# Reordering of the tail of the output-projection plan: router transposes, router matmuls, router softmax steps and squared sums across the tensor, scalar and vector engines

A Trainium2 kernel in raw Bass, reviewed for correctness before it was run.

## The reference

~~~python
import jax, jax.numpy as jnp
from jax import lax
import numpy as np
D_MODEL = 2048
BATCH = 1
SEQ = 512
DEPTH = 1
GRID_W = 64
CTX_LEN = 256
MLA_HEADS = 8
MLA_NOPE = 128
MLA_ROPE = 64
MLA_QK_DIM = MLA_NOPE + MLA_ROPE
MLA_V = 128
MLA_Q_RANK = 512
MLA_KV_RANK = 256
NA_HEADS = 8
NA_HEAD_DIM = 128
NA_KH = 8
NA_KW = 16
MLA_OUT = MLA_HEADS * MLA_V
NA_WIDTH = NA_HEADS * NA_HEAD_DIM
MIX_WIDTH = MLA_OUT + NA_WIDTH
IN_MLA = MLA_Q_RANK + MLA_KV_RANK + MLA_ROPE
IN_WIDTH = IN_MLA + 3 * NA_WIDTH
N_EXPERTS = 16
EC_CAPACITY_FACTOR = 2
D_EXPERT = 1024
ROPE_THETA = 10000.0
EPS = 1e-6
Q_BLOCK = 128
N_MOD = 6
MLA_SCALE = MLA_QK_DIM ** -0.5
NA_SCALE = NA_HEAD_DIM ** -0.5
kernel_name = "hybrid_mla_natten_ec_moe_dit"
def rms_norm(x, g):
    xf = x.astype(jnp.float32)
    y = xf * lax.rsqrt(jnp.mean(xf * xf, axis=-1, keepdims=True) + EPS)
    return (y * g.astype(jnp.float32)).astype(x.dtype)
def modulate(x, shift, scale):
    return x * (1 + scale) + shift
def axial_rope_tables(n_tokens):
    t = jnp.arange(n_tokens)
    row = (t // GRID_W).astype(jnp.float32)
    col = (t % GRID_W).astype(jnp.float32)
    n_freq = MLA_ROPE // 4
    inv = ROPE_THETA ** (-jnp.arange(n_freq, dtype=jnp.float32) / n_freq)
    ang = jnp.concatenate([row[:, None] * inv, col[:, None] * inv], axis=-1)
    return jnp.cos(ang), jnp.sin(ang)
def apply_rope(x, cos, sin):
    half = MLA_ROPE // 2
    c = cos[:, None, :].astype(x.dtype)
    s = sin[:, None, :].astype(x.dtype)
    x1, x2 = x[..., :half], x[..., half:]
    return jnp.concatenate([x1 * c - x2 * s, x1 * s + x2 * c], axis=-1)
def rope_tail(t, cos, sin):
    return jnp.concatenate([t[..., :MLA_NOPE], apply_rope(t[..., MLA_NOPE:], cos, sin)], axis=-1)
def mla_q(p, g_qa, w_qb, g_q, cos, sin):
    B, T, _ = p.shape
    cq = p[..., :MLA_Q_RANK]
    q = (rms_norm(cq, g_qa) @ w_qb).reshape(B, T, MLA_HEADS, MLA_QK_DIM)
    q = rms_norm(q, g_q)
    if cos is not None:
        q = rope_tail(q, cos, sin)
    return q
def mla_kv(p, g_kva, w_kvb, g_k, cos, sin):
    B, T, _ = p.shape
    ckv = p[..., MLA_Q_RANK:MLA_Q_RANK + MLA_KV_RANK]
    k_pe = p[..., MLA_Q_RANK + MLA_KV_RANK:IN_MLA]
    kv = (rms_norm(ckv, g_kva) @ w_kvb).reshape(B, T, MLA_HEADS, MLA_NOPE + MLA_V)
    k_nope, v = kv[..., :MLA_NOPE], kv[..., MLA_NOPE:]
    k_pe = jnp.broadcast_to(k_pe[:, :, None, :], (B, T, MLA_HEADS, MLA_ROPE))
    k = rms_norm(jnp.concatenate([k_nope, k_pe], axis=-1), g_k)
    if cos is not None:
        k = rope_tail(k, cos, sin)
    return k, v
def na_q(p, g_q):
    B, T, _ = p.shape
    q = p[..., IN_MLA:IN_MLA + NA_WIDTH].reshape(B, T, NA_HEADS, NA_HEAD_DIM)
    return rms_norm(q, g_q)
def na_kv(p, g_k):
    B, T, _ = p.shape
    k = p[..., IN_MLA + NA_WIDTH:IN_MLA + 2 * NA_WIDTH].reshape(B, T, NA_HEADS, NA_HEAD_DIM)
    v = p[..., IN_MLA + 2 * NA_WIDTH:IN_WIDTH].reshape(B, T, NA_HEADS, NA_HEAD_DIM)
    return rms_norm(k, g_k), v
def context_attn(q, k, v, scale):
    s = jnp.einsum('bqhd,bkhd->bhqk', q, k, preferred_element_type=jnp.float32) * scale
    p = jax.nn.softmax(s, axis=-1).astype(v.dtype)
    return jnp.einsum('bhqk,bkhd->bqhd', p, v)
def dense_attn_with_ctx(q, k, v, k_ctx, v_ctx, scale):
    B, T, H, Dk = q.shape
    Dv = v.shape[-1]
    nb = T // Q_BLOCK
    k_all = jnp.concatenate([k, k_ctx], axis=1)
    v_all = jnp.concatenate([v, v_ctx], axis=1)
    qb = q.reshape(B, nb, Q_BLOCK, H, Dk).transpose(1, 0, 2, 3, 4)
    def block(qi):
        s = jnp.einsum('bqhd,bkhd->bhqk', qi, k_all, preferred_element_type=jnp.float32) * scale
        p = jax.nn.softmax(s, axis=-1).astype(v_all.dtype)
        return jnp.einsum('bhqk,bkhd->bqhd', p, v_all)
    o = lax.map(block, qb)
    return o.transpose(1, 0, 2, 3, 4).reshape(B, T, H, Dv)
def neighbourhood_attn_with_ctx(q, k, v, k_ctx, v_ctx, rpb, rows):
    B, T, H, D = q.shape
    kh = min(NA_KH, rows)
    kw = NA_KW
    n_loc = kh * kw
    qg = q.reshape(B, rows, GRID_W, H, D)
    kg = k.reshape(B, rows, GRID_W, H, D)
    vg = v.reshape(B, rows, GRID_W, H, D)
    col = jnp.arange(GRID_W)
    col_start = jnp.clip(col - kw // 2, 0, GRID_W - kw)
    col_idx = col_start[:, None] + jnp.arange(kw)[None, :]
    col_off = col_idx - col[:, None] + (NA_KW - 1)
    def row_block(r):
        rs = jnp.clip(r - kh // 2, 0, rows - kh)
        qr = lax.dynamic_index_in_dim(qg, r, axis=1, keepdims=False)
        kband = lax.dynamic_slice_in_dim(kg, rs, kh, axis=1)
        vband = lax.dynamic_slice_in_dim(vg, rs, kh, axis=1)
        kwin = kband[:, :, col_idx]
        vwin = vband[:, :, col_idx]
        row_off = rs + jnp.arange(kh) - r + (NA_KH - 1)
        bias = rpb[:, row_off[None, :, None], col_off[:, None, :]]
        s_loc = jnp.einsum('bqhd,brqwhd->bhqrw', qr, kwin,
                           preferred_element_type=jnp.float32) * NA_SCALE
        s_loc = s_loc + bias[None].astype(jnp.float32)
        s_ctx = jnp.einsum('bqhd,bkhd->bhqk', qr, k_ctx,
                           preferred_element_type=jnp.float32) * NA_SCALE
        s = jnp.concatenate([s_loc.reshape(B, H, GRID_W, n_loc), s_ctx], axis=-1)
        p = jax.nn.softmax(s, axis=-1).astype(v.dtype)
        p_loc = p[..., :n_loc].reshape(B, H, GRID_W, kh, kw)
        p_ctx = p[..., n_loc:]
        return (jnp.einsum('bhqrw,brqwhd->bqhd', p_loc, vwin)
                + jnp.einsum('bhqk,bkhd->bqhd', p_ctx, v_ctx))
    o = lax.map(row_block, jnp.arange(rows))
    return o.transpose(1, 0, 2, 3, 4).reshape(B, T, H, D)
def merge_heads(o_mla, o_na, g_out_mla, g_out_na, w_out):
    B, T = o_mla.shape[:2]
    a = rms_norm(o_mla.reshape(B, T, MLA_OUT), g_out_mla)
    b = rms_norm(o_na.reshape(B, T, NA_WIDTH), g_out_na)
    return jnp.concatenate([a, b], axis=-1) @ w_out
def expert_choice_ffn(h, w_router, w_gate, w_up, w_down):
    B, T, D = h.shape
    cap = EC_CAPACITY_FACTOR * T // N_EXPERTS
    aff = jax.nn.softmax(jnp.einsum('btd,de->bte', h, w_router,
                                    preferred_element_type=jnp.float32), axis=-1)
    g, idx = lax.top_k(aff.transpose(0, 2, 1), cap)
    xs = jax.vmap(lambda hb, ib: hb[ib])(h, idx)
    a = jnp.einsum('becd,edf->becf', xs, w_gate)
    u = jnp.einsum('becd,edf->becf', xs, w_up)
    y = jnp.einsum('becf,efd->becd', jax.nn.silu(a) * u, w_down) * g[..., None].astype(h.dtype)
    return jax.vmap(lambda yb, ib: jnp.zeros((T, D), yb.dtype).at[ib.reshape(-1)].add(yb.reshape(-1, D)))(y, idx)
def setup_inputs(seed: int = 0) -> dict:
    key = jax.random.key(seed)
    ks = jax.random.split(key, 32)
    f32 = jnp.float32
    D = D_MODEL
    def nrm(k, shape, scale):
        return jax.random.normal(k, shape, f32) * scale
    def gain(k, shape):
        return 1.0 + 0.02 * jax.random.normal(k, shape, f32)
    return {
        "x": nrm(ks[0], (BATCH, SEQ, D), 1.0),
        "c": nrm(ks[1], (BATCH, D), 1.0),
        "ctx": nrm(ks[2], (BATCH, CTX_LEN, D), 1.0),
        "c_ctx": nrm(ks[3], (D,), 1.0),
        "w_mod": nrm(ks[4], (DEPTH, D, N_MOD * D), 0.5 * D ** -0.5),
        "b_mod": nrm(ks[5], (DEPTH, N_MOD * D), 0.01),
        "g_norm1": gain(ks[6], (DEPTH, D)),
        "w_in": nrm(ks[7], (DEPTH, D, IN_WIDTH), D ** -0.5),
        "g_qa": gain(ks[8], (DEPTH, MLA_Q_RANK)),
        "w_qb": nrm(ks[9], (DEPTH, MLA_Q_RANK, MLA_HEADS * MLA_QK_DIM), MLA_Q_RANK ** -0.5),
        "g_kva": gain(ks[10], (DEPTH, MLA_KV_RANK)),
        "w_kvb": nrm(ks[11], (DEPTH, MLA_KV_RANK, MLA_HEADS * (MLA_NOPE + MLA_V)), MLA_KV_RANK ** -0.5),
        "g_q_mla": gain(ks[12], (DEPTH, MLA_QK_DIM)),
        "g_k_mla": gain(ks[13], (DEPTH, MLA_QK_DIM)),
        "g_q_na": gain(ks[14], (DEPTH, NA_HEAD_DIM)),
        "g_k_na": gain(ks[15], (DEPTH, NA_HEAD_DIM)),
        "rpb_na": nrm(ks[16], (DEPTH, NA_HEADS, 2 * NA_KH - 1, 2 * NA_KW - 1), 0.1),
        "g_out_mla": gain(ks[17], (DEPTH, MLA_OUT)),
        "g_out_na": gain(ks[18], (DEPTH, NA_WIDTH)),
        "w_out": nrm(ks[19], (DEPTH, MIX_WIDTH, D), MIX_WIDTH ** -0.5),
        "g_norm2": gain(ks[20], (DEPTH, D)),
        "w_router": nrm(ks[21], (DEPTH, D, N_EXPERTS), D ** -0.5),
        "w_gate": nrm(ks[22], (DEPTH, N_EXPERTS, D, D_EXPERT), D ** -0.5),
        "w_up": nrm(ks[23], (DEPTH, N_EXPERTS, D, D_EXPERT), D ** -0.5),
        "w_down": nrm(ks[24], (DEPTH, N_EXPERTS, D_EXPERT, D), D_EXPERT ** -0.5),
    }
def reference(x, c, ctx, c_ctx, w_mod, b_mod, g_norm1, w_in, g_qa, w_qb, g_kva, w_kvb,
              g_q_mla, g_k_mla, g_q_na, g_k_na, rpb_na, g_out_mla, g_out_na, w_out,
              g_norm2, w_router, w_gate, w_up, w_down):
    B, T, D = x.shape
    rows = T // GRID_W
    cos, sin = axial_rope_tables(T)
    for l in range(DEPTH):
        last = l == DEPTH - 1
        mod_lat = (jax.nn.silu(c) @ w_mod[l] + b_mod[l]).reshape(B, N_MOD, 1, D)
        mod_ctx = (jax.nn.silu(c_ctx)[None] @ w_mod[l] + b_mod[l]).reshape(1, N_MOD, 1, D)
        h = modulate(rms_norm(x, g_norm1[l]), mod_lat[:, 0], mod_lat[:, 1])
        hc = modulate(rms_norm(ctx, g_norm1[l]), mod_ctx[:, 0], mod_ctx[:, 1])
        p_lat = h @ w_in[l]
        p_ctx = hc @ w_in[l]
        q_m = mla_q(p_lat, g_qa[l], w_qb[l], g_q_mla[l], cos, sin)
        k_m, v_m = mla_kv(p_lat, g_kva[l], w_kvb[l], g_k_mla[l], cos, sin)
        kc_m, vc_m = mla_kv(p_ctx, g_kva[l], w_kvb[l], g_k_mla[l], None, None)
        o_m = dense_attn_with_ctx(q_m, k_m, v_m, kc_m, vc_m, MLA_SCALE)
        q_n = na_q(p_lat, g_q_na[l])
        k_n, v_n = na_kv(p_lat, g_k_na[l])
        kc_n, vc_n = na_kv(p_ctx, g_k_na[l])
        o_n = neighbourhood_attn_with_ctx(q_n, k_n, v_n, kc_n, vc_n, rpb_na[l], rows)
        x = x + mod_lat[:, 2] * merge_heads(o_m, o_n, g_out_mla[l], g_out_na[l], w_out[l])
        if not last:
            oc_m = context_attn(mla_q(p_ctx, g_qa[l], w_qb[l], g_q_mla[l], None, None), kc_m, vc_m, MLA_SCALE)
            oc_n = context_attn(na_q(p_ctx, g_q_na[l]), kc_n, vc_n, NA_SCALE)
            ctx = ctx + mod_ctx[:, 2] * merge_heads(oc_m, oc_n, g_out_mla[l], g_out_na[l], w_out[l])
        h2 = modulate(rms_norm(x, g_norm2[l]), mod_lat[:, 3], mod_lat[:, 4])
        x = x + mod_lat[:, 5] * expert_choice_ffn(h2, w_router[l], w_gate[l], w_up[l], w_down[l])
        if not last:
            hc2 = modulate(rms_norm(ctx, g_norm2[l]), mod_ctx[:, 3], mod_ctx[:, 4])
            ctx = ctx + mod_ctx[:, 5] * expert_choice_ffn(hc2, w_router[l], w_gate[l], w_up[l], w_down[l])
    return x
_drawn_inputs = setup_inputs
def setup_inputs(seed=0):
    import zlib
    import numpy as np
    out = dict(_drawn_inputs(seed))
    spreads = {}
    factors = {'b_mod': 3.359,
     'g_norm1': 8.0,
     'g_qa': 8.0,
     'g_kva': 8.0,
     'g_q_mla': 8.0,
     'g_k_mla': 8.0,
     'g_q_na': 8.0,
     'g_k_na': 8.0,
     'rpb_na': 8.0,
     'g_out_mla': 8.0,
     'g_out_na': 8.0,
     'g_norm2': 8.0}
    for name, (base, spread) in spreads.items():
        noise = np.random.default_rng([zlib.crc32(name.encode()), seed]).standard_normal(out[name].shape)
        drawn = base * np.exp(spread * noise) if base else spread * noise
        out[name] = __import__('jax').numpy.asarray(drawn.astype(out[name].dtype))
    for name, factor in factors.items():
        out[name] = (out[name] * factor).astype(out[name].dtype)
    return out
~~~

## The kernel before

This version passed the check below.

Parts that the change does not touch are left out, as marked.

~~~python
from contextlib import ExitStack
import numpy as np
import concourse.bass as bass
from concourse import mybir
F32 = mybir.dt.float32
F32R = mybir.dt.float32r
U32 = mybir.dt.uint32
ALU = mybir.AluOpType
ACT = mybir.ActivationFunctionType
AX = mybir.AxisListType
P = 128
D = 2048
KD = D // P
SEQ = 512
CTX = 256
TOK = SEQ + CTX
LT = SEQ // P
AT = TOK // P
GRID_W = 64
ROWS = SEQ // GRID_W
HEADS = 8
NOPE = 128
ROPE = 64
QK = NOPE + ROPE
VD = 128
Q_RANK = 512
KV_RANK = 256
NA_D = 128
NA_KH = 8
NA_KW = 16
IN_MLA = Q_RANK + KV_RANK + ROPE
NA_W = HEADS * NA_D
N_EXP = 16
F_EXP = 1024
CAP = 2 * SEQ // N_EXP
EPS = 1e-6
MLA_SCALE = QK ** -0.5
NA_SCALE = NA_D ** -0.5
NB = 512
MODB = D // NB
NEG = -3.0e38
KF = F_EXP // P
PAIRS = N_EXP // 2
PRE = 10
PIECES = KD + KF
KV_N = IN_MLA - Q_RANK
KEYS_2 = TOK // 2
QKV_N = Q_RANK // P * QK + KV_RANK // P * (NOPE + VD)
SLOT_AT = [4, 5, 0, 1, 6, 7, 2, 3, 8, 12]
RING = 8
ACC_SLOTS = (9, 8)
ARENA_KB = 208
SLOT_OF_PIECE = [*range(PRE), *range(RING - 1), ACC_SLOTS[1], RING - 1]
SLOT_OF_PIECE += [n % RING for n in range(PAIRS * PIECES - len(SLOT_OF_PIECE))]
TWOS = range(41, 177)
SCRATCH = 2048
HALF = D // 2
assert ROWS == NA_KH and P % ROWS == 0
MOD_RING = 6
MOD_K = KD // (2 * MODB)
W_AHEAD = {0: 1, 2: 2, 4: 3}
HALO = NA_KW // 2 * ROWS
WIN = P + 2 * HALO
NA_KEYS = SEQ + 2 * HALO
NA_CHUNKS = NA_KEYS // P + CTX // P
UNITS = 2 * LT
KQ = 4
N_BLOCKS = 6
W_KV = 4
W_NA = 8
NW = W_NA + 4 * N_BLOCKS
# ... lines 72 to 78 left out
SLOTS = [(w, tile) for w in range(W_KV, NW) for tile in range(tiles_of(w))]
N_ACC = first_acc(NW - 1) + AT
Q_ACC = first_acc(W_NA)
K_ACC = first_acc(W_NA + 8)
V_ACC = first_acc(W_NA + 16)
LAST_OF = {t - LT: t for t in range(LT)}
# ... lines 85 to 87 left out
SLOT_OF = {n: s for s, n in LAST_OF.items()}
S_FROM, S_TO = -LT, len(SLOTS) + 5
ROTATE_LAG = 9
BLOCK_AT = [SLOTS.index((W_NA + 4 * b, 0)) for b in range(N_BLOCKS)]
# ... lines 92 to 95 left out
def turn_at(s, lag):
    for n in (acc_at(s, lag + 3), acc_at(s, lag + 5)):
        if n is not None and turn_lag(n) + lag == s - SLOT_OF[n]:
            return n
    return None
# ... lines 101 to 106 left out
MODS = 16
MOD_OPS = MODS * KD
MOD_LAG = 4
MOD_FIRST, MOD_LAST = 4, BLOCK_AT[5] - 6
# ... lines 111 to 122 left out
MOD_AT = mod_schedule()
MOD_SLOT = {j: s for s, js in MOD_AT.items() for j in js}
# ... lines 125 to 128 left out
MOD_GROUP = 4
GROUPS = MODS // MOD_GROUP
def group_is_row(q):
    return mod_is_row(MOD_GROUP * q)
def mod_sums_at(q):
    return sum(1 if group_is_row(i) else 2 for i in range(q + 1)) - (not group_is_row(q))
MOD_SUMS = mod_sums_at(GROUPS - 1)
def groups_ended(s, lag):
    return [q for q in range(GROUPS) if MOD_SLOT[KD * MOD_GROUP * (q + 1) - 1] + lag == s]
PROJ_A = {1: 1, 3: 4, 5: 7}
PROJ_B = {0: 0, 1: 2, 2: 3, 3: 5, 4: 6, 5: 8, 6: 9}
TURNS = {1: (0,), 2: (1, 2), 3: (3,), 4: (4, 5), 5: (6,), 6: (7, 8), 7: (9,)}
FIRST_A = {1: 0, 2: 2, 3: 4, 5: 7}
FIRST_B = {1: 1, 2: 3, 3: 5, 4: 6, 5: 8, 6: 9}
FIRST_TURNS = {2: (0, 1), 3: (2, 3), 4: (4, 5), 5: (6,), 6: (7, 8), 7: (9,)}
PREP = LT + AT
SPLITS = 4
NA_SPLIT = {3: 0, 4: 1, 5: 2}
NA_PASSES = range(1, HEADS - 2)
PADS = 4
EARLY = HEADS - 1
OUT_BLOCKS = 2 * MODB
def attention_plan():
    plan = []
    for h in range(HEADS):
        g = h + 1
        proj_a, proj_b, turns_at = (FIRST_A, FIRST_B, FIRST_TURNS) if h == 0 else (PROJ_A, PROJ_B, TURNS)
        for u in range(UNITS):
# ... lines 157 to 172 left out
            if n >= 1:
                plan.append(("turn", (n - 1) // UNITS, (n - 1) % UNITS))
            plan.append(("exp", h, u))
            if g < HEADS and u < 2:
                plan.append((("wkv_hi", "wkv_lo")[u], g, 0))
# ... lines 178 to 183 left out
            if 0 <= at <= SPLITS:
                plan += [("split_lo", 0, at - 1)] * (at > 0) + [("split_hi", 0, at)] * (at < SPLITS)
    h, last = HEADS - 1, UNITS - 1
    rest = [("early", n // EARLY, n % EARLY) for n in range(UNITS, 2 * EARLY)]
    plan += [("mix_low", h, last - 2), ("pv", h, last - 1)] + rest[0:2]
    plan += [("turn", h, last), ("out_turn", h, last - 1)] + rest[2:4]
    plan += [("pv", h, last), ("mix_low", h, last - 1)] + rest[4:]
    return plan + [("out_turn", h, last), ("mix_low", h, last)] + [(kind, 1, c) for c in range(SPLITS // 2) for kind in ("split_hi", "split_lo")]
PLAN = attention_plan()
def first_prep(s):
# ... lines 194 to 201 left out
    if at % 2 == 0 and at // 2 < PREP:
        steps.append(("proj", 0, at // 2))
    i = (at - 3) // 2
    if at >= 3 and at % 2 == 1 and i < PREP:
        steps += [("norm", 0, i)] * (i >= LT) + [("prep_turn", 0, i)]
    return steps
def out_depth(b):
    return KD // 2 if b < MODB else KD // 4
def out_unit(b, i):
    return 2 * b + i // 4 if b < MODB else b + MODB
def out_row(b, i):
    return i if b < MODB else HEADS + (b // MODB - 1) * (HEADS // 2) + i
LAST_TILES = [(2, 0), (2, 1), (3, 0), (2, 2), (3, 1), (2, 3), (3, 2), (3, 3)]
FINAL = [(nb, tile) for nb in range(MODB - 2) for tile in range(LT)] + LAST_TILES
ENDS = [(b, tile) for b in range(2 * MODB) for tile in range(LT)] + [(2 * MODB + nb, tile) for nb, tile in FINAL]
N_OUT = len(ENDS)
def end_of(b, tile):
    return ENDS.index((b, tile))
def final_of(nb, tile):
    return FINAL.index((nb, tile))
def out_steps():
    steps = [(0, 0, EARLY, 8), (0, 1, EARLY, 8), (0, 2, 0, 4), (0, 3, 0, 4), (0, 2, 4, 8), (0, 3, 4, 8)]
    steps += [(b, tile, 4 * c, 4 * c + 4) for b in range(1, MODB) for c in range(2) for tile in range(LT)]
    return steps + [(b, tile, 0, 4) for b in range(MODB, 3 * MODB - 2) for tile in range(LT)]
def out_plan():
    plan, due = [], []
    for at, (b, tile, lo, hi) in enumerate(out_steps()):
        plan.append(("project", b, tile, lo, hi))
        u = out_unit(b, lo)
        if b and tile < 2:
            plan.append(("split", u + 1, tile, 0, 0))
        elif u == 2 * OUT_BLOCKS - 3:
            plan.append(("split", u + 2, tile - 2, 0, 0))
        if b >= 2 * MODB:
            due += [(at + 1, "x1_turn", b - 2 * MODB, tile, 0, 0), (at + 2, "route", b - 2 * MODB, tile, 0, 0)]
        plan += [d[1:] for d in due if d[0] == at]
    after = {1: [d[1:] for d in due if d[0] == at + 1], 3: [d[1:] for d in due if d[0] > at + 1] + [("x1_turn", 2, 0, 0, 0)],
             5: [("route", 2, 0, 0, 0), ("x1_turn", 2, 1, 0, 0)], 7: [("route", 2, 1, 0, 0), ("x1_turn", 3, 0, 0, 0)],
             9: [("route", 3, 0, 0, 0), ("x1_turn", 2, 2, 0, 0)], 10: [("soft", 0, 0, 0, 0)],
             11: [("route", 2, 2, 0, 0), ("x1_turn", 3, 1, 0, 0)], 12: [("soft_end", 0, 0, 0, 0)],
             13: [("route", 3, 1, 0, 0), ("x1_turn", 2, 3, 0, 0)], 14: [("soft", 0, 1, 0, 0), ("aff", 0, 0, 0, 0)],
             15: [("route", 2, 3, 0, 0), ("x1_turn", 3, 2, 0, 0), ("squares", 0, 0, 0, 0), ("soft_end", 0, 1, 0, 0), ("route", 3, 2, 0, 0),
                  ("x1_turn", 3, 3, 0, 0), ("soft", 0, 2, 0, 0), ("aff", 0, 1, 0, 0), ("route", 3, 3, 0, 0), ("soft_end", 0, 2, 0, 0)]}
    for i, (nb, tile) in enumerate(LAST_TILES):
        for half in range(2):
            plan.append(("project", 2 * MODB + nb, tile, 2 * half, 2 * half + 2))
            plan += after.get(2 * i + half, [])
    return plan
OUT_PLAN = out_plan()
class Arena:
    def __init__(self, tensor):
        self.tensor = tensor
    def take(self, at, *dims):
        at = int(at)
        n = int(np.prod(dims))
        flat = self.tensor[:, at:at + n]
        if len(dims) == 1:
            return flat
        names = "abc"[:len(dims)]
        sizes = dict(zip(names[1:], dims[1:]))
        return flat.rearrange(f"p ({' '.join(names)}) -> p {' '.join(names)}", **sizes)
def build_layer(nc, t, out):
    ctx = ExitStack()
    with ctx:
        def sb(name, shape, dt=F32):
            return ctx.enter_context(nc.sbuf_tensor(name, shape, dt))
        def ps(name, shape):
            return ctx.enter_context(nc.psum_tensor(name, shape, F32))
        def sem(name):
            return ctx.enter_context(nc.semaphore(name))
        def dram(name, shape):
            return nc.dram_tensor(name, shape, F32, kind="Internal").ap()
        modrow_d = dram("modrow_d", (1, D))
        qT_d = dram("qT_d", (HEADS, NA_D, SEQ))
        kT_d = dram("kT_d", (HEADS, NA_D, TOK))
        v_d = dram("v_d", (TOK, NA_W))
        x1_d = [dram(f"x1_d{i}", (SEQ, HALF)) for i in range(2)]
        K = 256
        arena = Arena(sb("arena", [P, ARENA_KB * K]))
        arena_at = nc.sbuf_base - 4 * ARENA_KB * K
        def own(name, at, *dims, dt=F32R):
            return nc.alloc_sbuf_tensor_at(name, [P, *dims], dt, offset=arena_at + 4 * int(at))[:]
# ... lines 284 to 434 left out
        SM = ps("SM", [P, 1024])
        SN = ps("SN", [P, 512])
        TM = ps("TM", [P, 1024])
        TN = ps("TN", [P, 512])
        MJ = ps("MJ", [P, 512])
        TR = ps("TR", [P, 512])
# ... lines 441 to 448 left out
        SM_KEYS = SM[:].rearrange("p (a b) -> p a b", b=NB)[:, :, 0:KEYS_2]
        MODBANK, RSTD_BANK = (POOL6[4], POOL6[5]), POOL6[3]
        AFF = [POOL6[0], POOL6[1]]
        LOGITS = [a[:, 256:256 + N_EXP] for a in AFF]
        LEAD = (TM[:, 0:SEQ], TN[:])
        O = (TM[:, 768:768 + VD], TN[:, 0:VD])
        OT = (TM[:, 896:896 + P], TN[:, P:2 * P])
# ... lines 456 to 488 left out
        res_in, router_in = sem("res_in"), sem("router_in")
        y_full, y_free, x1_add = sem("y_full"), sem("y_free"), sem("x1_add")
        route_set, few_full, few_set = sem("route_set"), sem("few_full"), sem("few_set")
        xt_full, xt_free, lg_part, lg_take, lg_full = (sem(n) for n in ("xt_full", "xt_free", "lg_part", "lg_take", "lg_full"))
# ... lines 493 to 496 left out
        LEAD_FROM = 2
        RANKED = LEAD_FROM + LT + 2 * LT
        REST_FROM = RANKED + 1
        ALL_FROM = LEAD_FROM + LT
# ... lines 501 to 557 left out
        LAST_SUM = (SM[:, 0:NB], SM[:, NB:2 * NB], SN[:], TN[:])
        block = ctx.enter_context(nc.Block())
        @block.sync
        def _(sp):
# ... lines 562 to 668 left out
            def store_x1(nb, u):
                cols = slice(nb * NB, (nb + 1) * NB)
                sp.wait_ge(x1_add, end_of(2 * MODB + nb, LT - 1) + 1)
                sp.wait_ge(wr_in[u % 3], wo_count(u))
                for tile in range(LT):
# ... lines 674 to 685 left out
            store_x1(0, 2 * OUT_BLOCKS - 1)
            sp.wait_ge(y_full, end_of(3 * MODB - 3, LT - 1) + 1)
            moe_load(1)
            store_x1(1, 2 * OUT_BLOCKS - 1)
            sp.wait_ge(y_full, end_of(3 * MODB - 2, LT - 1) + 1)
            store_x1(2, 2 * OUT_BLOCKS - 1)
            moe_load(4)
            sp.wait_ge(y_full, N_OUT)
            for n in (0, 7):
                moe_load(n)
            sp.wait_ge(x1_add, N_OUT)
            sp.wait_ge(lg_part, LT * MODB)
            moe_load(PRE - 2)
# ... lines 699 to 714 left out
        def _(pe):
# ... lines 716 to 724 left out
            def mod_columns(pos):
# ... lines 726 to 732 left out
                mm.then_inc(ma_col, 1)
            def three_passes(dst, k, tile, w, j, n, first, last):
                rows = slice(tile * P, (tile + 1) * P)
                cols = slice(j * n, (j + 1) * n)
                pe.matmul(dst, h_hi[:, k, rows], w_hi[w % 2][:, cols], start=first, stop=False)
                pe.matmul(dst, h_hi[:, k, rows], w_lo[w % 3][:, cols], start=False, stop=False)
                return pe.matmul(dst, h_lo[:, k, rows], w_hi[w % 2][:, cols], start=False, stop=last)
            def qa_step(k):
                kq, j = k // 4, k % 4
# ... lines 742 to 846 left out
            for s in range(S_FROM, S_TO):
# ... lines 848 to 868 left out
                n = turn_at(s, 0)
                if n is not None and n < V_ACC:
                    turn(n)
                for q in groups_ended(s, MOD_LAG):
                    combine(q)
                for q in groups_ended(s, MOD_LAG + 4):
                    if not group_is_row(q):
                        turn_sums(q)
                for kind, g, i in first_prep(s):
# ... lines 878 to 953 left out
            def project(p, tile, steps):
                n, depth = end_of(p, tile), out_depth(p)
                if steps[0] == 0:
                    if n >= N_OUT - 4:
# ... lines 958 to 994 left out
            def turn_x1(nb, tile):
                r = final_of(nb, tile)
                pe.wait_ge(x1_add, end_of(2 * MODB + nb, tile) + 1)
                if r:
                    pe.wait_ge(xt_free, r)
# ... lines 1000 to 1004 left out
                mm.then_inc(xt_full, 1)
            def route(nb, tile):
                r = final_of(nb, tile)
                pe.wait_ge(xt_free, r + 1)
                if r == 0:
# ... lines 1010 to 1015 left out
            def join_logits(tile):
                pe.wait_ge(lg_take, tile + 1)
                pe.wait_ge(y_free, N_OUT - 8)
                if tile >= 2:
                    pe.wait_ge(lg_step, 3 * (tile - 2) + 1)
                    pe.wait_ge(at_free, tile - 1)
                pe.matmul(LOGITS[tile % 2], lgT[:, tile % 2, :], sel[:], start=True, stop=True).then_inc(lg_full, 1)
            def keep_clock(n):
                for i in range(n):
                    pe.matmul(TM[:, NB:NB + P], ident[:], ones[:], start=True, stop=True)
            def shift_part():
                pe.wait_ge(router_in, 32)
                pe.wait_ge(route_set, 2)
                pe.wait_ge(y_free, 1)
                for k in range(KD):
                    mm = pe.matmul(MJ[0:1, 128:128 + N_EXP], shift2[:, k:k + 1], w_router[:, k, :], start=(k == 0), stop=(k == KD - 1))
                mm.then_inc(few_full, 1)
            def spread_shift():
                pe.wait_ge(few_set, 1)
                pe.matmul(MJ[:, 160:160 + N_EXP], ones[0:1, :], lbrow[:], start=True, stop=True).then_inc(few_full, 1)
            def turn_aff(tile):
                pe.wait_ge(lg_aff, tile + 1)
                pe.wait_ge(y_free, N_OUT - 8)
                if tile >= 2:
                    pe.wait_ge(at_free, tile - 1)
                pe.transpose(AFF[tile % 2][0:N_EXP, 0:P], probs_r[:, tile, 0:N_EXP], ident[:]).then_inc(at_full, 1)
            for kind, a, tile, lo, hi in OUT_PLAN:
                if kind == "project":
                    project(a, tile, range(lo, hi))
                    if (a, tile, lo) == (1, 0, 0):
                        shift_part()
                    if (a, tile, lo) == (1, 1, 0):
                        spread_shift()
                elif kind == "soft":
                    join_logits(tile)
                elif kind == "aff":
                    turn_aff(tile)
                elif kind == "x1_turn":
                    if (a, tile) == (MODB - 1, LT - 1):
                        pe.wait_ge(y_free, N_OUT - 1)
                        keep_clock(2)
                    turn_x1(a, tile)
                elif kind == "route":
                    if (a, tile) == (MODB - 1, LT - 1):
                        keep_clock(2)
                    route(a, tile)
            def spread_lead(tile):
                pe.wait_ge(few_set, LEAD_FROM + tile + 1)
                if tile == 0:
                    pe.wait_ge(y_free, N_OUT)
                for e in range(2):
                    mm = pe.transpose(LEAD[e][:, tile * P:(tile + 1) * P], lead_p[:, tile, e:e + 1].broadcast_to([P, P]), ident[:])
                mm.then_inc(few_full, 1)
            def turn_picked():
                pe.wait_ge(few_set, REST_FROM + 1)
                for tile in range(LT):
                    mm = pe.transpose(SN[:, tile * N_EXP:(tile + 1) * N_EXP], picked[:, tile * P:(tile + 1) * P], ident[0:N_EXP, 0:N_EXP])
                mm.then_inc(few_full, 1)
            def count_picked():
                pe.wait_ge(few_set, REST_FROM + 2)
                flat = picked_t[:].rearrange("p a b -> p (a b)")
                for i in range(LT):
                    mm = pe.matmul(TN[:, i * N_EXP:LT * N_EXP], ones[:] if i else tri[:], flat[:, 0:(LT - i) * N_EXP],
                                   start=(i == 0), stop=(i == LT - 1))
                mm.then_inc(few_full, 1)
            join_logits(LT - 1)
            spread_lead(0)
            spread_lead(1)
            turn_aff(LT - 2)
            spread_lead(2)
            keep_clock(4)
            spread_lead(3)
            turn_aff(LT - 1)
            keep_clock(28)
            def gather_first(k):
                if k == 0:
                    pe.wait_ge(member_set, 1)
                if k in (0, 4):
                    pe.wait_ge(x1_scaled, LT * (k // 4 + 1))
                if k >= 2:
# ... lines 1096 to 1161 left out
            GU = [SM[:, 0:512], SM[:, 512:1024], TM[:, 0:512], TM[:, 512:1024]]
# ... lines 1163 to 1190 left out
            def turn_act(pair, more):
                if pair == 0:
                    pe.wait_ge(idx_set, 3)
                if not more:
                    pe.wait_ge(gate2_set, MODB)
                for q in range(2):
# ... lines 1197 to 1218 left out
            for pair in range(PAIRS):
                more = pair + 1 < PAIRS
                for k in range(KD):
# ... lines 1222 to 1236 left out
                    if pair and k in (1, 2):
                        spread(pair - 1, 3, 2 * k - 2, 2 * k)
                    if not more and k in (4, 6, 8, 10):
                        spread_gate2(k // 2 - 2)
                    if k == (12 if pair else 14):
# ... lines 1242 to 1261 left out
        def _(sc):
# ... lines 1263 to 1284 left out
            for pos in range(2 * MODB):
# ... lines 1286 to 1290 left out
                if pos % 2 == 0:
                    high(pos // 2 + 1)
            def squares(n):
                if n:
                    sc.wait_ge(ss_done, n)
# ... lines 1296 to 1305 left out
                else:
                    for i in range(4):
                        last = sc.activation(junk_b[:, i * P:(i + 1) * P], bank(n)[:, i * P:(i + 1) * P], ACT.Square,
                                             accum_out=n_ss[:, 4 * (n % 2) + i:4 * (n % 2) + i + 1])
                    last.then_inc(ss_done, 1)
            def take_v(n):
                j = n - Q_ACC
# ... lines 1313 to 1318 left out
            def turned(n):
                sc.wait_ge(tq_full, n + 1)
                if n < LT:
                    for i in range(4):
                        last = sc.activation(cqT[:, i, n * P:(n + 1) * P], TR[:, i * P:(i + 1) * P], ACT.Copy, scale=gqa[:, i:i + 1])
                    last.then_inc(tq_free, 1)
                elif n < Q_ACC:
                    tile = n - LT
                    for i in range(2):
                        last = sc.activation(ckvT[:, i, tile * P:(tile + 1) * P], TR[:, i * P:(i + 1) * P], ACT.Copy, scale=gkva[:, i:i + 1])
                    last.then_inc(tq_free, 1)
                else:
                    j = n - Q_ACC
# ... lines 1332 to 1369 left out
            for s in range(S_FROM, S_TO):
# ... lines 1371 to 1374 left out
                n = acc_at(s, 1)
                if n is not None and n < V_ACC:
                    squares(n)
                elif n is not None:
                    take_v(n)
                n = turn_at(s, 1)
                if n is not None and n < V_ACC:
                    turned(n)
                for q in groups_ended(s, MOD_LAG + 2):
# ... lines 1384 to 1423 left out
                sc.activation(o_sb[:, n % 2, :], O[group], ACT.Copy, scale=one).then_inc(o_set, 1)
                sc.wait_ge(o_set, n + 1)
                if n:
                    sc.wait_ge(o_free, n)
                sc.activation(junk_c, o_sb[:, n % 2, :], ACT.Square,
                              accum_out=o_ss[:, LT * group + tile, h:h + 1]).then_inc(o_free, 1)
            def high_out(h, u):
                n, tile = UNITS * h + u, u // 2
                k = (u % 2) * HEADS + h
                sc.wait_ge(ot_full, n + 1)
                sc.activation(mix_hi[k][:, tile * P:(tile + 1) * P], OT[u % 2], ACT.Copy, scale=gout[:, k:k + 1]).then_inc(mix_high, 1)
            def high_w_out(u, c):
                two = slice(2 * c, 2 * c + 2)
                if c == 0:
                    sc.wait_ge(wr_in[u % 3], wo_count(u))
                    if u >= 3:
                        wait_unit(sc, u - 3)
                sc.activation(wo_hi[u % 3][:, two, :], wo_raw[u % 3][:, two, :], ACT.Copy).then_inc(wo_high, 1)
            for kind, h, i in PLAN:
                if kind == "proj":
                    square_prep(h, i)
                elif kind == "wkv_hi":
                    high_wkv(h)
                elif kind == "exp":
                    softmax_exp(h, i)
                elif kind == "turn":
                    take_turned(h, i)
                elif kind == "pv":
                    take_out(h, i)
                elif kind == "out_turn":
                    high_out(h, i)
                elif kind == "split_hi":
                    high_w_out(2 * h + i // 2, i % 2)
            def router_exp(tile):
                one = slice(tile % 2, tile % 2 + 1)
                sc.wait_ge(lg_step, 3 * tile + 3)
                sc.activation(probs_r[:, tile, 0:N_EXP], logits[:, tile, :], ACT.Exp, bias=r_nmx[:, one],
                              accum_out=r_sum[:, one]).then_inc(lg_exp, 1)
            def take_x1(nb, tile):
                r = final_of(nb, tile)
                sc.wait_ge(xt_full, r + 1)
                if r >= 2:
                    sc.wait_ge(lg_part, r - 1)
                sc.copy(x1T[r % 2], TR[:].rearrange("p (a b) -> p a b", b=P)).then_inc(xt_free, 1)
                if (nb, tile) == (MODB - 1, LT - 1):
                    return
                if r:
                    sc.wait_ge(e_sqd, r)
                sc.activation(junk_d, x1[:, tile, nb * NB:(nb + 1) * NB], ACT.Square,
                              accum_out=e_ss[:, tile, nb:nb + 1]).then_inc(e_sqd, 1)
            for kind, a, tile, lo, hi in OUT_PLAN:
                if kind == "split":
                    high_w_out(a, tile)
                elif kind == "x1_turn":
                    take_x1(a, tile)
                elif kind == "soft_end":
                    router_exp(tile)
                if (kind, a) == ("route", MODB - 1):
                    sc.wait_ge(x1_add, end_of(3 * MODB - 1, tile) + 1)
                    sc.dma_start(x1_block(MODB - 1, tile), x1[:, tile, D - NB:D]).then_inc(rows_out, 16)
            router_exp(LT - 1)
            sc.wait_ge(x1_out, 16 * LT * (MODB - 1))
            sc.wait_ge(e_rsd, 2 * LT)
            for nb in range(MODB):
                if nb == MODB - 1:
                    sc.wait_ge(rows_out, 16 + 16 * LT)
                cols = slice(nb * NB, (nb + 1) * NB)
                for tile in range(LT):
                    sc.activation(x1[:, tile, cols], x1[:, tile, cols], ACT.Copy, scale=e_rs[:, tile:tile + 1]).then_inc(x1_scaled, 1)
            sc.wait_ge(rows_0_in, 16)
            sc.activation(rows_0, rows_0, ACT.Copy, scale=rows_rs[0]).then_inc(rows_set, 1)
            def high_rows(pair, b):
                sc.wait_ge(y_done, 4 * pair + b + 1)
                sc.copy(y_hi[b % 2], y_sb[b % 2]).then_inc(y_high, 1)
            for pair in range(PAIRS):
                if pair:
                    high_rows(pair - 1, 3)
                if pair == 0:
                    sc.wait_ge(rows_1_in, 32)
                    sc.activation(rows_1, rows_1, ACT.Copy, scale=rows_rs[1]).then_inc(rows_set, 1)
                if pair == PAIRS - 1:
                    for j in range(MODB):
                        sc.wait_ge(sum_gated, 2 * LT * (j + 1))
                        sc.copy(gate2_b[:, j * NB:(j + 1) * NB], (SN, TN)[j % 2][:]).then_inc(gate2_set, 1)
                sc.wait_ge(mt_full, pair + 1)
                sc.copy(memberT, MJ[:]).then_inc(mt_set, 1)
                sc.wait_ge(blocks_done, 2 * pair + 1)
                if pair:
                    sc.wait_ge(at2_full, 2 * pair)
                for b in range(2):
                    sc.activation(act_on[pair][:, b * NB:(b + 1) * NB], SM[:, b * NB:(b + 1) * NB], ACT.Silu).then_inc(silu_done, 1)
                for b in range(3):
                    high_rows(pair, b)
        @block.gpsimd
        def _(po):
# ... lines 1519 to 1595 left out
            for s in range(S_FROM, S_TO):
                n = acc_at(s, 1)
                if n is not None and n < V_ACC:
                    roots(n)
                n = acc_at(s, ROTATE_LAG)
                if n is not None and LT <= n < 2 * LT:
                    rotate_key(n - LT)
                if s == BLOCK_AT[5] - 1:
# ... lines 1604 to 1646 left out
        def _(ve):
# ... lines 1648 to 1687 left out
            HALVES = ((0, SEQ), (SEQ, TOK))
# ... lines 1689 to 1829 left out
            for s in range(S_FROM, S_TO):
# ... lines 1831 to 1834 left out
                n = acc_at(s, 2)
                if n is not None and n < V_ACC:
                    normed(n)
                if s == BLOCK_AT[5] - 1:
# ... lines 1839 to 1843 left out
                for q in groups_ended(s, MOD_LAG + 5):
                    if not group_is_row(q):
                        take_turned_sums(q)
                for kind, g, i in first_prep(s):
# ... lines 1848 to 1927 left out
            def residual(p, tile):
                n, group, nb = end_of(p, tile), min(p // MODB, 1), p % MODB
                cols = slice(nb * NB, (nb + 1) * NB)
                ve.wait_ge(y_full, n + 1)
                if n >= 2:
                    ve.wait_ge(x1_add, n - 1)
                ve.scalar_tensor_tensor(gated[n % 2], y_bank(n), g_rs[:, LT * group + tile:LT * group + tile + 1], gate1_b[:, cols],
                                        ALU.mult, ALU.mult).then_inc(y_free, 1)
                ve.wait_ge(y_free, n + 1)
                ve.tensor_tensor(x1[:, tile, cols], x1[:, tile, cols], gated[n % 2], ALU.add).then_inc(x1_add, 1)
            def take_logits(tile):
                ve.wait_ge(lg_part, final_of(MODB - 1, tile) + 1)
                if tile >= 2:
                    ve.wait_ge(lg_full, tile - 1)
                ve.tensor_copy(lgT[:, tile % 2, :], MJ[:, tile * P:(tile + 1) * P]).then_inc(lg_take, 1)
            def soft(tile):
                a = tile % 2
                one = slice(a, a + 1)
# ... lines 1946 to 1950 left out
                ve.tensor_reduce(r_mx[:, one], logits[:, tile, :], AX.X, ALU.max).then_inc(lg_step, 1)
                ve.wait_ge(lg_step, 3 * tile + 2)
                ve.tensor_scalar(r_nmx[:, one], r_mx[:, one], -1.0, None, ALU.mult).then_inc(lg_step, 1)
            def soft_end(tile):
                a = tile % 2
                one, p = slice(a, a + 1), probs_r[:, tile, 0:N_EXP]
                ve.wait_ge(lg_exp, tile + 1)
                ve.reciprocal(r_inv[:, one], r_sum[:, one]).then_inc(lg_rec, 1)
                ve.wait_ge(lg_rec, tile + 1)
                ve.tensor_scalar(lead_p[:, tile, :], probs_r[:, tile, 0:2], r_inv[:, one], 2.0 ** 60, ALU.mult, ALU.mult).then_inc(few_set, 1)
                ve.wait_ge(few_set, LEAD_FROM + tile + 1)
                ve.tensor_scalar(p, p, r_inv[:, one], None, ALU.mult).then_inc(lg_aff, 1)
            def take_aff(tile):
                n = P // ROWS
                ve.wait_ge(at_full, tile + 1)
                dst = affT[0:N_EXP, :].rearrange("e (r c) -> e c r", c=GRID_W)[:, n * tile:n * tile + n, :]
                ve.tensor_copy(dst, AFF[tile % 2][0:N_EXP, 0:P].rearrange("e (c r) -> e c r", r=ROWS)).then_inc(at_free, 1)
            def last_squares():
                last = x1[:, LT - 1, D - NB:D]
                ve.wait_ge(x1_add, N_OUT)
                ve.wait_ge(e_sqd, LT * MODB - 1)
                ve.tensor_tensor_reduce(junk_d, last, last, 1.0, 0.0, ALU.mult, ALU.add,
                                        e_ss[:, LT - 1, MODB - 1:MODB]).then_inc(e_sqd, 1)
            def square_sum(tile):
                ve.wait_ge(e_sqd, final_of(MODB - 1, tile) + 1)
                ve.tensor_reduce(e_sum[:, tile:tile + 1], e_ss[:, tile, :], AX.X, ALU.add).then_inc(e_sumd, 1)
            for kind, a, tile, lo, hi in OUT_PLAN:
                if kind == "split":
                    low_w_out(a, tile)
                elif kind == "project":
                    if hi == out_depth(a):
                        residual(a, tile)
                    if (a, tile, lo) == (1, 0, 0):
                        ve.wait_ge(few_full, 1)
                        ve.tensor_copy(lbrow[:], MJ[0:1, 128:128 + N_EXP]).then_inc(few_set, 1)
                    if (a, tile, lo) == (1, 1, 0):
                        ve.wait_ge(few_full, 2)
                        ve.tensor_copy(lbias[:], MJ[:, 160:160 + N_EXP]).then_inc(few_set, 1)
                elif kind == "squares":
                    last_squares()
                elif kind == "soft":
                    if tile == 0:
                        ve.wait_ge(few_set, 2)
                    soft(tile)
                elif kind == "soft_end":
                    soft_end(tile)
                elif kind == "aff":
                    take_aff(tile)
                elif kind == "route" and a == MODB - 1:
                    take_logits(tile)
                    if tile < LT - 1:
                        square_sum(tile)
                    if tile == LT - 2:
                        square_sum(LT - 1)
            soft(LT - 1)
            take_aff(LT - 2)
            soft_end(LT - 1)
            ve.wait_ge(router_in, 48)
            for e in range(2):
                for tile in range(LT):
                    n = LT * e + tile
                    if n == 0:
                        ve.wait_ge(few_full, LEAD_FROM + LT)
                    if n >= 2:
                        ve.wait_ge(few_set, LEAD_FROM + LT + n - 1)
                    ve.scalar_tensor_tensor(junk_lead[n % 2], LEAD[e], lead_p[:, tile, e:e + 1], lead_mask[:, tile, :], ALU.subtract, ALU.is_gt,
                                            accum_out=lead_rank[:, tile, e:e + 1]).then_inc(few_set, 1)
                    if (e, tile) == (0, 0):
                        take_aff(LT - 1)
            ve.wait_ge(few_set, RANKED)
            ve.tensor_scalar(lead_slot, lead_rank, 1.0, None, ALU.add).then_inc(few_set, 1)
            ve.wait_ge(few_set, REST_FROM)
            scores_e = affT[0:N_EXP, :]
            def top_eight(r):
                eight = slice(8 * r, 8 * r + 8)
                if r == 0:
                    ve.wait_ge(at_free, LT)
                else:
                    ve.wait_ge(top_step, 2 * r)
                ve.max(topv[:, eight], scores_e).then_inc(top_step, 1)
                ve.wait_ge(top_step, 2 * r + 1)
                ve.match_replace(scores_e, topv[:, eight], scores_e, -1.0).then_inc(top_step, 1)
            def pick():
                ve.wait_ge(top_step, 2 * CAP // 8)
                ve.tensor_scalar(picked.rearrange("e (c r) -> e c r", r=ROWS), scores_e.rearrange("e (r c) -> e c r", c=GRID_W), -1.0, None,
                                 ALU.is_equal).then_inc(few_set, 1)
            def take_picked():
                ve.wait_ge(few_full, ALL_FROM + 1)
                ve.tensor_copy(picked_t[:], SN[:, 0:LT * N_EXP].rearrange("p (a b) -> p a b", b=N_EXP)).then_inc(few_set, 1)
            def take_slots():
                ve.wait_ge(few_full, ALL_FROM + 2)
                ve.wait_ge(few_set, REST_FROM + 2)
                ve.tensor_tensor(slot_t[:], TN[:, 0:LT * N_EXP].rearrange("p (a b) -> p a b", b=N_EXP), picked_t[:],
# ... lines 2044 to 2141 left out
            for pair in range(PAIRS):
                more = pair + 1 < PAIRS
                if pair:
                    accumulate(pair - 1, 3, 0, LT)
                if not more:
                    for j in range(MODB):
                        gate_sum(j)
# ... lines 2149 to 2161 left out
                if more:
                    for q in range(2 if pair else 4):
                        take_xsT(pair + 1, q)
                if not more:
                    ve.wait_ge(gate2_set, MODB)
                    ve.wait_ge(sum_gated, 2 * 16)
# ... lines 2168 to 2190 left out
CONST_SIZES = (("ident", P), ("slot_no", CAP), ("token_no", 2 * LT), ("cos2", LT * ROPE), ("sin2", LT * ROPE), ("sel", N_EXP), ("g1", KD), ("g2", KD), ("gqa", Q_RANK // P),
               ("gkva", KV_RANK // P), ("gq_b", QK), ("gkt_b", ROPE), ("gk_nope", 1), ("gq_nope", 1), ("gqn", 1), ("gkn", 1), ("gout", KD),
               ("bcol", 2 * KD), ("bcol2", 2 * KD))
CONSTS = sum(n for _, n in CONST_SIZES)
CONSTS_KEPT = P + CAP + 2 * LT
CONST_AT = {}
for _name, _n in CONST_SIZES:
    CONST_AT[_name] = (sum(n for _, n in CONST_SIZES[:len(CONST_AT)]), _n)
COLUMN_ORDER = np.arange(SEQ).reshape(ROWS, GRID_W).T.reshape(-1)
def shape_constants():
# ... lines 2201 to 2208 left out
    return {
# ... lines 2210 to 2213 left out
        "slot_no": np.tile(np.arange(1, CAP + 1, dtype=np.float32), (P, 1)),
# ... lines 2215 to 2234 left out
def laid_out(inputs):
# ... lines 2236 to 2240 left out
    consts = shape_constants() | {
        "g1": columns(g["g_norm1"]), "g2": columns(g["g_norm2"]), "gqa": columns(g["g_qa"]), "gkva": columns(g["g_kva"]),
        "gq_b": np.tile(g["g_q_mla"], (P, 1)), "gkt_b": np.tile(g["g_k_mla"][NOPE:], (P, 1)),
# ... lines 2244 to 2277 left out
def kernel(**inputs):
# ... lines 2279 to 2282 left out
    t = {k: nc.dram_tensor(f"in_{k}", a.shape, mybir.dt.from_np(a.dtype), kind="ExternalInput").ap() for k, a in arrays.items()}
    out = nc.dram_tensor("out_x", (1, SEQ, D), F32, kind="ExternalOutput").ap()
# ... lines 2285 to 2288 left out
~~~

## The change

The change shortens the path from the last output-projection tiles to the router's affinities. It gives the router's exponential its own plan entry. The router work of tiles (2,3) and (3,2) moves between the two halves of the last projection, and the squares of the last column block run before the transposed copy on the scalar engine. The vector engine forms the last two squared sums as soon as their inputs exist, and a few more filler matmuls keep the tensor engine's clock up.

~~~diff
--- before.py
+++ after.py
@@ -237,12 +237,13 @@
         plan += [d[1:] for d in due if d[0] == at]
     after = {1: [d[1:] for d in due if d[0] == at + 1], 3: [d[1:] for d in due if d[0] > at + 1] + [("x1_turn", 2, 0, 0, 0)],
              5: [("route", 2, 0, 0, 0), ("x1_turn", 2, 1, 0, 0)], 7: [("route", 2, 1, 0, 0), ("x1_turn", 3, 0, 0, 0)],
              9: [("route", 3, 0, 0, 0), ("x1_turn", 2, 2, 0, 0)], 10: [("soft", 0, 0, 0, 0)],
-             11: [("route", 2, 2, 0, 0), ("x1_turn", 3, 1, 0, 0)], 12: [("soft_end", 0, 0, 0, 0)],
-             13: [("route", 3, 1, 0, 0), ("x1_turn", 2, 3, 0, 0)], 14: [("soft", 0, 1, 0, 0), ("aff", 0, 0, 0, 0)],
-             15: [("route", 2, 3, 0, 0), ("x1_turn", 3, 2, 0, 0), ("squares", 0, 0, 0, 0), ("soft_end", 0, 1, 0, 0), ("route", 3, 2, 0, 0),
-                  ("x1_turn", 3, 3, 0, 0), ("soft", 0, 2, 0, 0), ("aff", 0, 1, 0, 0), ("route", 3, 3, 0, 0), ("soft_end", 0, 2, 0, 0)]}
+             11: [("route", 2, 2, 0, 0), ("x1_turn", 3, 1, 0, 0), ("exp", 0, 0, 0, 0)], 12: [("soft_end", 0, 0, 0, 0)],
+             13: [("route", 3, 1, 0, 0), ("x1_turn", 2, 3, 0, 0)],
+             14: [("route", 2, 3, 0, 0), ("x1_turn", 3, 2, 0, 0), ("soft", 0, 1, 0, 0), ("aff", 0, 0, 0, 0), ("exp", 0, 1, 0, 0)],
+             15: [("squares", 0, 0, 0, 0), ("route", 3, 2, 0, 0), ("x1_turn", 3, 3, 0, 0), ("soft_end", 0, 1, 0, 0), ("soft", 0, 2, 0, 0),
+                  ("route", 3, 3, 0, 0), ("aff", 0, 1, 0, 0), ("exp", 0, 2, 0, 0), ("soft_end", 0, 2, 0, 0)]}
     for i, (nb, tile) in enumerate(LAST_TILES):
         for half in range(2):
             plan.append(("project", 2 * MODB + nb, tile, 2 * half, 2 * half + 2))
             plan += after.get(2 * i + half, [])
@@ -1052,9 +1053,9 @@
                     turn_aff(tile)
                 elif kind == "x1_turn":
                     if (a, tile) == (MODB - 1, LT - 1):
                         pe.wait_ge(y_free, N_OUT - 1)
-                        keep_clock(2)
+                        keep_clock(6)
                     turn_x1(a, tile)
                 elif kind == "route":
                     if (a, tile) == (MODB - 1, LT - 1):
                         keep_clock(2)
@@ -1459,15 +1460,20 @@
                 sc.wait_ge(lg_step, 3 * tile + 3)
                 sc.activation(probs_r[:, tile, 0:N_EXP], logits[:, tile, :], ACT.Exp, bias=r_nmx[:, one],
                               accum_out=r_sum[:, one]).then_inc(lg_exp, 1)
             def take_x1(nb, tile):
-                r = final_of(nb, tile)
+                r, last = final_of(nb, tile), nb == MODB - 1
+                if last and tile < LT - 1:
+                    sc.wait_ge(x1_add, end_of(2 * MODB + nb, tile) + 1)
+                    square_x1(nb, tile)
                 sc.wait_ge(xt_full, r + 1)
                 if r >= 2:
                     sc.wait_ge(lg_part, r - 1)
                 sc.copy(x1T[r % 2], TR[:].rearrange("p (a b) -> p a b", b=P)).then_inc(xt_free, 1)
-                if (nb, tile) == (MODB - 1, LT - 1):
-                    return
+                if not last:
+                    square_x1(nb, tile)
+            def square_x1(nb, tile):
+                r = final_of(nb, tile)
                 if r:
                     sc.wait_ge(e_sqd, r)
                 sc.activation(junk_d, x1[:, tile, nb * NB:(nb + 1) * NB], ACT.Square,
                               accum_out=e_ss[:, tile, nb:nb + 1]).then_inc(e_sqd, 1)
@@ -1475,9 +1481,9 @@
                 if kind == "split":
                     high_w_out(a, tile)
                 elif kind == "x1_turn":
                     take_x1(a, tile)
-                elif kind == "soft_end":
+                elif kind == "exp":
                     router_exp(tile)
                 if (kind, a) == ("route", MODB - 1):
                     sc.wait_ge(x1_add, end_of(3 * MODB - 1, tile) + 1)
                     sc.dma_start(x1_block(MODB - 1, tile), x1[:, tile, D - NB:D]).then_inc(rows_out, 16)
@@ -1986,9 +1992,11 @@
                     if (a, tile, lo) == (1, 1, 0):
                         ve.wait_ge(few_full, 2)
                         ve.tensor_copy(lbias[:], MJ[:, 160:160 + N_EXP]).then_inc(few_set, 1)
                 elif kind == "squares":
+                    square_sum(LT - 2)
                     last_squares()
+                    square_sum(LT - 1)
                 elif kind == "soft":
                     if tile == 0:
                         ve.wait_ge(few_set, 2)
                     soft(tile)
@@ -1997,12 +2005,10 @@
                 elif kind == "aff":
                     take_aff(tile)
                 elif kind == "route" and a == MODB - 1:
                     take_logits(tile)
-                    if tile < LT - 1:
+                    if tile < LT - 2:
                         square_sum(tile)
-                    if tile == LT - 2:
-                        square_sum(LT - 1)
             soft(LT - 1)
             take_aff(LT - 2)
             soft_end(LT - 1)
             ve.wait_ge(router_in, 48)
~~~

## The check

The check is the build for the chip, then a run in the instruction-level simulator with its race detector on. The run must end, and the outputs must be finite and agree with the reference within bounds. The ways it can end:

A. it passes
B. a data race: two accesses to the same memory (SBUF, PSUM or DRAM) that nothing orders, a PSUM bank conflict among them
C. a semaphore race: a wait that different increments can meet, or an increment or clear that is not ordered with a wait and can change what the wait sees
D. deadlock or hang: instructions wait on each other for ever, whether the build finds the cycle, the simulator stops, or the run times out
E. NaN or inf turns up in an output or on the way
F. wrong values: finite, but they differ from the reference by more than the check allows
G. a read of memory that was never written or still holds another tile's data, or an access out of bounds
H. the build refuses the kernel: no space, an operand or instruction that the hardware rules do not allow, or a check of the builder such as low-precision accumulation
I. the chip stops the program with an error

## The review, before the run

**Numbers used.** `FINAL` gives r = 8..15 to (2,0), (2,1), (3,0), (2,2), (3,1), (2,3), (3,2), (3,3). `N_OUT` is 48. The order of r is unchanged, so `xt_full`, `xt_free` and `lg_part` keep their meaning.

**Squares: safe.** `square_x1` waits `e_sqd >= r`. ScalarE now squares r = 10, 12 and 14 before the copy, still in rising r. `x1_add` waits of 43, 45 and 47 cover the reads. VectorE adds the sixteenth increment after `ve.wait_ge(e_sqd, LT * MODB - 1)`. `square_sum(2)` needs 15, met by r = 14. `square_sum(3)` needs 16 and follows `last_squares`. The four sums still run in order 0, 1, 2, 3, each ahead of its `soft`. `junk_d` passes between engines under the same wait.

**Deadlock: none found.**
- ScalarE: take(3,1), exp 0, take(2,3), take(3,2), exp 1, take(3,3), exp 2.
- exp 1 needs `lg_step >= 6`, from `soft(1)`. That needs `join_logits(1)`, which needs `take_logits(1)`.
- `route(3,3)` needs `xt_free >= 16`, and take(3,3) needs only x1_turn(3,3) and `lg_part >= 14`.
- `take_aff(1)` comes after `take_logits(3)` on VectorE, as `turn_aff(1)` comes after `route(3,3)` on TensorE.

**x1T and TR: safe.** The copy waits `lg_part >= r - 1` before it reuses `x1T[r % 2]`. The next transpose waits `xt_free >= r`.

**AFF and LOGITS banks: safe.** The PE order is still join 1, aff 0, join 2, aff 1, join 3. `pe.wait_ge(at_free, tile - 1)` and `lg_aff` order every read before the next write of the bank. AFF occupies columns 0:128 and LOGITS columns 256:272, so in `join_logits` this `at_free` wait guards a bank, not bytes.

**Filler matmuls: safe.** `keep_clock(6)` writes `TM[:, NB:NB + P]` after `y_free >= N_OUT - 1`, as before.

**MJ: the place that deserves the least trust.** Every `route` accumulates into MJ, with one 128-column slice per token tile. `take_logits(tile)` reads `MJ[:, tile * P:(tile + 1) * P]` on VectorE. All four slices share one 2 KiB bank and the same partitions. The Trainium skill's PSUM page says accesses to one bank and quadrant by two engines collide even at disjoint columns.

The only visible wait by TensorE on that read is `pe.wait_ge(lg_take, tile + 1)` in `join_logits`. Before the change, each join stood between a route of block 3 and the next route:
- route(3,0), join 0, route(2,2);
- route(3,1), join 1, route(2,3);
- route(3,2), join 2, route(3,3).

The new plan keeps the first and third but breaks the second. Entry 13 ends with route(3,1) and x1_turn(2,3). Entry 14 then has project(3,3,0:2), **route(2,3)**, x1_turn(3,2) and only then `soft 1`.

Other orderings of `take_logits(1)` before route(2,3):
- route(2,3) waits `xt_free >= 14`. That is ScalarE's copy, which waits `xt_full >= 14` and `lg_part >= 12` and nothing after `take_logits(1)`.
- x1_turn(2,3) waits `x1_add >= 46`, from residual(2,3), earlier on VectorE.
- The `y_free` increments that project(3,3) could need come from residuals before `take_logits(1)`.
- VectorE's next increments are `lg_take` = 2, first awaited in join 1, and `e_sumd` for tile 1, whose result is needed by `soft(1)`.

So a VectorE read of MJ columns 128:256 and TensorE writes of columns 384:512 are unordered. Timing does not close it. After project(3,2), VectorE spends roughly 1.4 µs in residual(3,2), then about 0.26 µs reading MJ. TensorE reaches route(2,3) after four matmuls, four transposes and about 1.3 µs of projection, close to the same moment.

Two things could rescue it. The six unseen lines of `route` might hold a wait on `lg_take`, which the old order made needless. The detector might count only bytes or actual overlap in time.

**Numerics.** No arithmetic changes apart from where operations sit in the order.

Chances: A 29%, B 62%, C 2%, D 3%, E 0.5%, F 1.5%, G 1%, H 0.5%, I 0.5%.

Forecast: B.

## The result

The version failed with a data race.

~~~text
PsumBankConflict: PSUM bank conflict (core 0): PE WRITE(MJ) and the earlier DVE READ(MJ) both use PSUM bank 6, partitions 0-31, and nothing orders them: the earlier instruction is DVE instruction #1385 and engine PE is only synchronized with DVE instructions through #1379. Two engines may not access one 2048-byte PSUM bank within the same 32-partition quadrant at the same time, reads included and whether or not their bytes overlap (here partitions 0-127 on DVE and 0-15 on PE): the bank is one single-ported RAM per partition and the hardware does not arbitrate. On trn2 the NEFF runs to completion and NRT reports TRAINIUM_NC_ERROR_TYPE_PSUM_COLLISION (NRT_EXEC_COMPLETED_WITH_ERR, code 1004), a colliding read can return corrupted data and a colliding Activation or DVE write is mostly dropped; measured for every pairing of a PE write, an Activation read or write and a DVE read or write in one block, clean across quadrants and across banks. Order the two with a semaphore wait, or put them on different banks. (neuron-cc's scheduler fences such pairs, in a pass concourse does not run; Tile serializes the accesses to each PSUM bank.)
Prior Instruction I-16123 : DVE TensorCopy wait:S[lg_part]>=13 out=[dt.float32@arena_set+37504:[[53248, 128], [1, 128]]] in=[dt.float32@MJ_set+128:[[512, 128], [1, 128]]]  update:S[lg_take]++1
Current Instruction I-6772 :  PE Matmult wait:S[xt_free]>=14 out=[dt.float32@MJ_set+384:[[512, 16], [1, 128]]] in=[dt.float32@arena_set+36352:[[53248, 128], [1, 128]], dt.float32@cst_set+584:[[1234, 128], [1, 16]]] start_tensor_calc=False stop_tensor_calc=False tile_size=(128, 32) tile_position=(0, 0) 
~~~

## The repair

A later version passed the same check. Against the failing version:

~~~diff
--- before.py
+++ after.py
@@ -234,19 +234,19 @@
             plan.append(("split", u + 2, tile - 2, 0, 0))
         if b >= 2 * MODB:
             due += [(at + 1, "x1_turn", b - 2 * MODB, tile, 0, 0), (at + 2, "route", b - 2 * MODB, tile, 0, 0)]
         plan += [d[1:] for d in due if d[0] == at]
     after = {1: [d[1:] for d in due if d[0] == at + 1], 3: [d[1:] for d in due if d[0] > at + 1] + [("x1_turn", 2, 0, 0, 0)],
              5: [("route", 2, 0, 0, 0), ("x1_turn", 2, 1, 0, 0)], 7: [("route", 2, 1, 0, 0), ("x1_turn", 3, 0, 0, 0)],
              9: [("route", 3, 0, 0, 0), ("x1_turn", 2, 2, 0, 0)], 10: [("soft", 0, 0, 0, 0)],
              11: [("route", 2, 2, 0, 0), ("x1_turn", 3, 1, 0, 0), ("exp", 0, 0, 0, 0)], 12: [("soft_end", 0, 0, 0, 0)],
              13: [("route", 3, 1, 0, 0), ("x1_turn", 2, 3, 0, 0)],
-             14: [("route", 2, 3, 0, 0), ("x1_turn", 3, 2, 0, 0), ("soft", 0, 1, 0, 0), ("aff", 0, 0, 0, 0), ("exp", 0, 1, 0, 0)],
+             14: [("x1_turn", 3, 2, 0, 0), ("soft", 0, 1, 0, 0), ("route", 2, 3, 0, 0), ("aff", 0, 0, 0, 0), ("exp", 0, 1, 0, 0)],
              15: [("squares", 0, 0, 0, 0), ("route", 3, 2, 0, 0), ("x1_turn", 3, 3, 0, 0), ("soft_end", 0, 1, 0, 0), ("soft", 0, 2, 0, 0),
                   ("route", 3, 3, 0, 0), ("aff", 0, 1, 0, 0), ("exp", 0, 2, 0, 0), ("soft_end", 0, 2, 0, 0)]}
     for i, (nb, tile) in enumerate(LAST_TILES):
         for half in range(2):
             plan.append(("project", 2 * MODB + nb, tile, 2 * half, 2 * half + 2))
             plan += after.get(2 * i + half, [])
     return plan
 OUT_PLAN = out_plan()
 class Arena:
~~~

## Why

**The fault.** Entry 14 of `after` now opens with `("route", 2, 3, 0, 0), ("x1_turn", 3, 2, 0, 0), ("soft", 0, 1, 0, 0)`. On the tensor engine, "soft" of tile 1 is `join_logits(1)`. Its `pe.wait_ge(lg_take, tile + 1)` is the first wait shown by which that engine learns that `take_logits(1)` has finished reading MJ. Before the change, `soft` of tile 1 stood in entry 14 and `route(2,3)` in entry 15, so the wait came first. The new plan puts `route(2,3)` ahead of it.

**The two instructions.** `FINAL` numbers (3,1) as 12 and (2,3) as 13.
- `take_logits(1)` waits `lg_part` for 12 + 1 = 13 and copies MJ columns 128 to 255. That is the message's DVE TensorCopy, with `wait:S[lg_part]>=13` and `MJ_set+128`.
- `route(2,3)` waits `xt_free` for 13 + 1 = 14. That is the message's Matmult, with `wait:S[xt_free]>=14` and output `MJ_set+384`.

The columns are disjoint, but both are in bank 6. The matmul writes partitions 0-15 and the copy reads 0-127, so both touch the first quadrant.

**Why nothing else orders them.** The last vector work known to the tensor engine by then is `residual(2,3)`, through x1_turn(2,3)'s wait for `x1_add` of 46. From that addition the vector code runs the three instructions of `soft_end(0)`, the two of `residual(3,2)`, and then the copy. The copy is therefore the sixth instruction after the addition. This matches #1379 and #1385 if the numbering counts only compute instructions. The ScalarE copy behind `xt_free` of 14 waits on nothing later than that.

**The repair.** Entry 14 becomes x1_turn(3,2), soft 1, `route(2,3)`, aff 0, exp 1. Moving `route(2,3)` behind `soft` is what removes the fault. The tensor engine now passes the wait for `lg_take` of 2 before it writes MJ again, and the vector copy itself raises that count. This is a cure: the order holds whatever the timing.

"soft" and "aff" keep their order on the vector engine, and "x1_turn" and "exp" keep theirs on the scalar engine. A `route` of block 2 does nothing on either, so of these three streams the repair alters the tensor engine's only.

Placing x1_turn(3,2) first does not help with this race. Its `x1_add` wait of 47 is met by `residual(3,2)`, which precedes `take_logits(1)` on the vector engine. The order soft 1, `route(2,3)`, x1_turn(3,2) would restore the same wait.

The other two handovers of MJ that the review lists were intact in the failing version: route(3,0), join 0, route(2,2), and route(3,2), join 2, route(3,3).

**Not involved.** `keep_clock(6)`, the separate "exp" entry, `square_x1` ahead of the copy, and the moved `square_sum` calls all remain in the version that passed.

**Not settled.** The evidence does not show whether the two accesses ever overlapped in time, or whether the failing version's output was wrong. The run stopped at the conflict.

## On a chip

It could do harm on a chip: the Trainium skill's PSUM page says that two engines on one bank and quadrant at once raise `PSUM_COLLISION` even at disjoint columns, with the run ending in status 1004 and colliding reads mostly returning wrong data. Here those would be the logits of token tile 1. Whether the copy and the matmul meet in time was not run.

## The review in hindsight

The review named the fault and chose the right letter. The deciding step was to treat MJ as one bank rather than four column slices, and to ask which wait tells TensorE that VectorE's read is over. Listing each route, join, route triple before and after the change then showed that only the second triple was broken. The tool's instructions are the pair it named, columns 384:512 against 128:256. It also followed the indirect paths through `xt_free` and `x1_add` and found that none reached the copy. The message confirms that nothing in the lines left out supplied the order.

One step rests on less than it claims. "Timing does not close it" uses "about 1.3 µs of projection", but the body of `project` that would fix the number of matmuls is not printed. The argument did not need that figure: the message objects because "nothing orders them", without appeal to when the two run.

## What to carry to other kernels

When a plan list drives several engines, moving an entry also moves every wait inside its handler. An entry can also move ahead of a wait in another entry that stays where it was, as `route(2,3)` did here. For each pair of entries whose order changes, ask whether an instruction of one relied on a wait in the other without naming it. In PSUM, make the check by bank and 32-partition quadrant, because disjoint columns of one bank and quadrant still conflict between engines. A read by one engine has to be ordered, by a direct or an indirect wait, before another engine's next write to the same bank and quadrant, even when the write belongs to another tile.
